# A change to a kernel

A Trainium2 kernel in Tile. Each change is traced through the code before it is run; then its result is given, and at the end why.

## The inputs

From the reference program:

~~~python
D_MODEL = 1024
BATCH = 1
SEQ = 256
DEPTH = 1
HEAD_DIM = 64
GRID_W = 64
NA_HEADS = 8
NA_WIN_ROWS = 8
NA_WIN_COLS = 16
NA_QCOL_BLOCK = 16
NA_KCOL_BLOCK = NA_QCOL_BLOCK + NA_WIN_COLS
DIL_CONFIGS = ((128, 1), (512, 4), (2048, 16))
DIL_HEADS_PER_GROUP = 4
DIL_N_GROUPS = len(DIL_CONFIGS)
DIL_QBLOCK = 64
ROT_DIM = HEAD_DIM // 4
ROPE_THETA = 500000.0
NA_WIDTH = NA_HEADS * HEAD_DIM
DIL_WIDTH = DIL_N_GROUPS * DIL_HEADS_PER_GROUP * HEAD_DIM
DIL_OUT_WIDTH = DIL_HEADS_PER_GROUP * HEAD_DIM
IN_WIDTH = 3 * NA_WIDTH + 3 * DIL_WIDTH + 2 * D_MODEL
PEER_HEADS = 8
PEER_NKEYS = 128
PEER_NEXPERTS = PEER_NKEYS * PEER_NKEYS
PEER_QDIM = 256
PEER_TOPK = 16
PEER_CHUNK = 256
PLE_DIM = 256
RMS_EPS = 1e-6
CHUNK = 64
Q_BLOCK = 128
MIX_WIDTH = D_MODEL
POOL_WIDTH = MIX_WIDTH // 2
POOL_WINDOWS = (2, 4, 8, 16)
POOL_GROUPS = len(POOL_WINDOWS)
POOL_GROUP_DIM = POOL_WIDTH // POOL_GROUPS
ATTN_WIDTH = MIX_WIDTH - POOL_WIDTH
DIFF_HEAD_DIM = 64
D_FF = 2816
EPS = 1e-6
def setup_inputs(seed=0):
    out = dict(first_inputs(seed))
    for name, value in second_inputs(seed + 1).items():
        if name != "x":
            out[name + "_2"] = value
    return out
def setup_inputs(seed=0):
    import zlib
    import numpy as np
    out = dict(_drawn_inputs(seed))
    spreads = {}
    factors = {'qk_norm_na': 3.072,
     'qk_norm_dil': 3.832,
     'norm_ple': 5.058,
     'lambda_q1_2': 2.919,
     'conv_b_2': 5.147,
     'pool_scale_2': 2.752,
     'attn_norm_g_2': 3.005,
     'norm_ffn_g_2': 3.534}
    for name, (base, spread) in spreads.items():
        noise = np.random.default_rng([zlib.crc32(name.encode()), seed]).standard_normal(out[name].shape)
        drawn = base * np.exp(spread * noise) if base else spread * noise
        out[name] = jnp.asarray(drawn.astype(out[name].dtype))
    for name, factor in factors.items():
        out[name] = (out[name] * factor).astype(out[name].dtype)
    return out
~~~

## The kernel

This version passes the check below. Parts that the changes do not touch are left out, as marked.

~~~python
from contextlib import ExitStack, contextmanager
import numpy as np
import concourse.bass as bass
import concourse.tile as tile
from concourse import mybir
from concourse._compat import with_exitstack
F32 = mybir.dt.float32
F32R = mybir.dt.float32r
F16 = mybir.dt.float16
BF = mybir.dt.bfloat16
I32 = mybir.dt.int32
U32 = mybir.dt.uint32
AF = mybir.ActivationFunctionType
OP = mybir.AluOpType
AX = mybir.AxisListType
PSUM = bass.MemoryType.PSUM
P = 128
S = 256
D = 1024
KD = D // P
# ... lines 21 to 23 left out
TOPK = 16
NROUTE = 48
NFIRST = 112
# ... lines 27 to 29 left out
TMIX = 3
# ... lines 31 to 34 left out
PD = 1
PE_ = 2
PF = 1
D0 = 1
D1 = 2
D2 = 2
D3 = 2
DP = 1
ROWAT = 1
# ... lines 44 to 59 stand in the diff
C_ID, C_BONE, C_INVF = 0, 128, 256
N_CONST = 257
ROW = [TOPK // (r + 1) for r in range(TOPK)]
OFF = [sum(ROW[:r]) for r in range(TOPK)]
NCAND = sum(ROW)
class HL:
    def __init__(self, hi, lo):
        self.hi, self.lo = hi, lo
    def __getitem__(self, i):
        return HL(self.hi[i], self.lo[i])
class Stream:
    def __init__(self, ctx, tc, nc, units, raw_bufs=4, part_bufs=3):
        self.tc, self.nc, self.units = tc, nc, units
        self.raw_bufs, self.ahead = raw_bufs, part_bufs - 1
        self.raw_pool = ctx.enter_context(tc.tile_pool(name="wraw", bufs=raw_bufs))
        self.part_pools = [ctx.enter_context(tc.tile_pool(name="wpart", bufs=part_bufs))]
        self.raw, self.part = {}, {}
        self.product = None
        self.loaded = self.split_to = self.used = 0
    def extend(self, ctx, bufs):
        self.part_pools.append(ctx.enter_context(self.tc.tile_pool(name="wpart2", bufs=bufs)))
        self.ahead += bufs
    def pieces(self, i, w):
        return [slice(0, w)] if i else [slice(0, w // 2), slice(w // 2, w)]
    def load(self, n):
        while self.loaded < min(n, len(self.units)):
            src = self.units[self.loaded]
            w = src.shape[1]
            r = self.raw_pool.tile([P, 1024], F32, name="wr", tag="wr")
            for c in self.pieces(self.loaded, w):
                self.nc.sync.dma_start(r[:, c], src[:, c])
            self.raw[self.loaded] = (r, w)
            self.loaded += 1
    def split(self, n):
        while self.split_to < min(n, len(self.units)):
            i = self.split_to
            self.load(i + 1)
            r, w = self.raw.pop(i)
            pool = self.part_pools[i % len(self.part_pools)]
            hi = pool.tile([P, 1024], F32R, name="wh", tag="wh")
            lo = pool.tile([P, 1024], F32R, name="wl", tag="wl")
            for c in self.pieces(i, w):
                self.last = [self.nc.scalar.activation(hi[:, c], r[:, c], AF.Copy).ins,
                             self.nc.vector.tensor_tensor(lo[:, c], r[:, c], hi[:, c].bitcast(F32), op=OP.subtract).ins]
            self.part[i] = HL(hi, lo)
            self.split_to += 1
            self.load(self.split_to + self.raw_bufs)
# ... lines 107 to 112 left out
    def get(self, ahead=None):
        i = self.used
        self.split(i + 1 + (self.ahead if ahead is None else ahead))
        self.used += 1
        return self.part.pop(i)
class Background:
    def __init__(self, stream):
        self.stream = stream
        self.jobs = []
        self.width = 1
    def add(self, gen):
        self.jobs.append(gen)
    def step(self, n=1):
        for _ in range(n):
            done = []
            for job in self.jobs[:self.width]:
                try:
                    with self.stream.first():
                        next(job)
                except StopIteration:
                    done.append(job)
            self.jobs = [j for j in self.jobs if j not in done]
    def drain(self):
        while self.jobs:
            self.step()
class Order:
# ... lines 139 to 143 left out
    def edge(self, after, before):
        info = mybir.DependencyInfo(mybir.DependencyClass.NoSync, mybir.DependencyReason.DATA)
        self.tc.add_manual_dep(after, before.name, info, reason="order")
# ... lines 147 to 168 left out
def pause(n):
    for _ in range(n):
        yield
def run(gen):
    for _ in gen:
        pass
@with_exitstack
def block_kernel(ctx, tc, nc, a, out, dbg=None):
    TT, TS, STT, ACT = nc.vector.tensor_tensor, nc.vector.tensor_scalar, nc.vector.scalar_tensor_tensor, nc.scalar.activation
    MM = nc.tensor.matmul
    def debug(name, ap):
        if dbg is not None and name in dbg:
            nc.sync.dma_start(dbg[name], ap)
    cst = ctx.enter_context(tc.tile_pool(name="cst", bufs=1))
    keep = ctx.enter_context(tc.tile_pool(name="keep", bufs=1))
    pmm = ctx.enter_context(tc.tile_pool(name="pmm", bufs=2, space=PSUM))
    ptr = ctx.enter_context(tc.tile_pool(name="ptr", bufs=2, space=PSUM))
    def even(pool, shape, name, dtype=F32, bufs=None):
        t = pool.tile([P, 512 // (4 if dtype in (F32, U32) else 2)], dtype, name=name, **({} if bufs is None else {"bufs": bufs}))
        n = int(np.prod(shape))
        v = t[:, :n]
        if len(shape) > 1:
            v = v.rearrange("p (a b) -> p a b", a=shape[0])
        return v
# ... lines 193 to 197 left out
    ident = cst.tile([P, P], F32, name="ident")
    nc.scalar.dma_start(ident, a["con"][:, :P])
    load_x(0)
    small = cst.tile([P, N_SMALL], F32, name="small")
# ... lines 202 to 215 left out
    cst.tile([P, 32], F32, name="room")
# ... lines 217 to 239 left out
    st = Stream(ctx, tc, nc, units, raw_bufs=4, part_bufs=3)
# ... lines 241 to 243 left out
    bg = Background(st)
    order = Order(tc, nc)
    hT = HL(keep.tile([P, KD, S], F32R, name="h_hi"), keep.tile([P, KD, S], F32R, name="h_lo"))
    def mm3(o, l, r, start, stop):
        MM(o, lhsT=l.hi, rhs=r.hi, start=start, stop=False)
        MM(o, lhsT=l.hi, rhs=r.lo, start=False, stop=False)
        st.product = MM(o, lhsT=l.lo, rhs=r.hi, start=False, stop=stop).ins
    def split(dst, src):
        ins = ACT(dst.hi, src, AF.Copy)
        TT(dst.lo, src, dst.hi.bitcast(F32), op=OP.subtract)
        return ins
    def even_odd(ap):
        return ap.rearrange("p (t n) -> p n t", t=2)
    def in_order(ap):
        return ap.rearrange("p (n t) -> p n t", t=2)
    def rms_rstd(pool, small_pool=None):
        if small_pool is not None or isinstance(pool, type):
            own = small_pool or pool
            ss, rstd = own.tile([P, 2, 2], F32, name="ss"), own.tile([P, 2], F32, name="rstd")
        else:
            ss, rstd = even(pool, (2, 2), "ss"), even(pool, (2,), "rstd")
# ... lines 265 to 276 left out
    class Norm:
# ... lines 278 to 298 left out
        def rest(self):
            self.transposes(1, 1)
            self.evacuate(1)
    def token_row(pool, rstd, ordered=False):
        dg = pool.tile([P, 2, P], F32, name="dg", bufs=1)
        for t in range(2):
            TS(dg[:, t, :], ident, rstd[:, t:t + 1], None, op0=OP.mult)
        p = ptr.tile([P, S], F32, name="row", tag="mm")
        MM(p, lhsT=ones, rhs=dg, start=True, stop=True)
        row = pool.tile([P, S], F32, name="row", bufs=1)
        if ordered:
            ACT(in_order(row), even_odd(p), AF.Copy)
        else:
            ACT(row, p, AF.Copy)
        return row
    def rescale(pool, row, dst, bufs=2):
        for k in range(0, KD, 2):
            r = pool.tile([P, 2, S], F32, name="rsc", bufs=bufs)
            TT(r, hT.hi[:, k:k + 2, :].bitcast(F32), hT.lo[:, k:k + 2, :].bitcast(F32), op=OP.add)
            TT(r, r, row[:, None, :].to_broadcast([P, 2, S]), op=OP.mult)
            split(dst[:, k:k + 2, :], r)
            yield
    def feature_unit(o, w, rhs, half=None):
        for i, k in enumerate(KORDER):
            if i == HOOK and half is not None:
                half()
            mm3(o, w[:, k * P:(k + 1) * P], rhs[:, k, :], i == 0, i == KD - 1)
    def new_acc():
        return [pacc.tile([P, 512], F32, name=f"acc{i}") for i in range(4)]
    def token_unit(acc, w, lhs, k, first, last):
        for t in range(2):
            for n in range(2):
                mm3(acc[2 * t + n], lhs[:, k, t * P:(t + 1) * P], w[:, n * 512:(n + 1) * 512], first, last)
    def finish(acc, lhs_k, add, norm=None, tokens_first=False):
        if norm is not None:
            order.begin()
        ws = [st.get(len(lhs_k) - 1 - i) for i in range(len(lhs_k))]
        quarters = [(t, n) for t in range(2) for n in range(2)] if tokens_first else [(t, n) for n in range(2) for t in range(2)]
        for b, (t, n) in enumerate(quarters):
            for i, w in enumerate(ws):
                l, k = lhs_k[i]
                mm3(acc[2 * t + n], l[:, k, t * P:(t + 1) * P], w[:, n * 512:(n + 1) * 512], False, i == len(ws) - 1)
            add(t, n)
            if len(st.part_pools) > 1:
                st.split(st.used + max(1, b))
            elif b in (1, 3):
                st.split(st.used + b // 2 + 1)
            if norm is not None and b:
                if b == 3:
                    norm.evacuate(0, slice(EARLY, 4))
# ... lines 349 to 360 stand in the diff
            c = slice(n * 512, (n + 1) * 512)
            TT(x[:, t, c], x[:, t, c], acc[2 * t + n], op=OP.add)
        return add
    with ExitStack() as ph:
        big = ph.enter_context(tc.tile_pool(name="b1", bufs=1))
        norm = Norm(G_MIX, second=ptr)
        for n in range(2):
            for t in range(2):
                if (t, n) != (1, 1):
                    norm.transposes(t, n)
            if n == 0:
                norm.evacuate(0)
# ... lines 373 to 375 left out
        mask = big.tile([P, 2, 512], BF, name="mask")
        with tc.tile_pool(name="mraw", bufs=1) as nr:
# ... lines 378 to 380 left out
            raw = nr.tile([P, P], F32, name="bones_raw")
            nc.sync.dma_start(raw, a["con"][:, C_BONE:C_BONE + P])
            ACT(bones, raw, AF.Copy)
        tiny = ph.enter_context(tc.tile_pool(name="t1", bufs=2))
        tiny.tile([P, 24], F32, name="room")
        wk = ph.enter_context(tc.tile_pool(name="w1", bufs=2))
# ... lines 387 to 393 left out
        psc = banks.enter_context(tc.tile_pool(name="psc", bufs=2, space=PSUM))
        def head_norm(raw, sq, dst, g0, rope):
            ss = ptr.tile([P, 2, S], F32, name="tr", tag="mm")
            MM(ss, lhsT=bones, rhs=sq.hi, start=True, stop=False)
            MM(ss, lhsT=bones, rhs=sq.lo, start=False, stop=True)
            yield
            rs = wk.tile([P, 2, S], F32, name="rs")
            ACT(rs, ss, AF.Ln, scale=1.0 / 64, bias=eps)
# ... lines 402 to 412 left out
        def scores():
            return psc.tile([P, 1024], F32, name="sc")
        def dilated(cj):
            yield from pause(PA)
            both = [scores() for _ in range(2)]
            ins = []
# ... lines 419 to 421 left out
            for qt in range(2):
                q = slice(qt * P, (qt + 1) * P)
                for g in range(3):
                    for h, sc in enumerate(both):
                        row = slice(64 * h, 64 * h + 64)
# ... lines 427 to 431 left out
            rest = [dilated_rest(2 * cj + h, sc) for h, sc in enumerate(both)]
# ... lines 433 to 435 left out
        def dilated_rest(j, sc):
            po, cj = 64 * (j % 2), j // 2
            row = slice(po, po + 64)
            mx = tiny.tile([P, 8], F32, name="mx")
            nc.vector.tensor_reduce(mx[:, 0:2], sc.rearrange("p (a b) -> p a b", a=2), axis=AX.X, op=OP.max)
            TS(mx[:, 2:4], mx[:, 0:2], -0.125, None, op0=OP.mult)
            pr = wk.tile([P, 2, 512], F32, name="pr", tag="pr")
# ... lines 443 to 466 left out
        def neighbourhood(hp):
            bias = wk.tile([P, 4, S], F32, name="pr", tag="pr")
# ... lines 469 to 471 left out
            sc = scores()
            ins = []
# ... lines 474 to 480 left out
            pr = bias.rearrange("p a b -> p (a b)")
            STT(pr, sc, 0.125, pr, op0=OP.mult, op1=OP.add)
            mx = tiny.tile([P, 12], F32, name="mxn")
# ... lines 484 to 508 left out
        for i, (c, n) in enumerate(((512, 512), (1024, 256), (0, 512))):
            ps = scores()
            per = 1024 // n
            for kk in range(KD // per):
# ... lines 513 to 519 left out
                if i == 0 and kk == 1:
                    rstd = rms_rstd(wk, tiny)
# ... lines 522 to 529 left out
        bg.width = WIDTH[0]
        late = ()
        for i in range(10):
            ps = pmm.tile([P, 2, S], F32, name="mm", tag="mm")
# ... lines 534 to 538 left out
            raw = wk.tile([P, 2, S], F32, name="raw", bufs=3)
# ... lines 540 to 543 left out
            split(sq, sf)
            if i < 6:
                cj, g = divmod(i, 3)
                jobs = [dilated(cj)] if g == 2 else []
                late = heads(raw, sq, qkd[:, :, 2 * g + cj, :], QK_DIL, True, jobs)
            else:
                late = heads(raw, sq, qka[:, :, i - 6, :], QK_NA, False, [neighbourhood(i - 6)])
        for i in range(8):
            ps = pmm.tile([P, 2, S], F32, name="mm", tag="mm")
            for j in range(2):
                feature_unit(ps[:, j, :], st.get(), hP)
                if i == 0 and j == LJ:
                    run(late)
                bg.step(STEPS[1])
            ACT(gates[:, 2 * i:2 * i + 2, :], ps, AF.Copy)
        bg.drain()
        banks.close()
        banks = ExitStack()
        pacc = banks.enter_context(tc.tile_pool(name="pacc", bufs=1, space=PSUM))
        with tc.issue_after(neighbourhood.last.ins):
            for i in range(4):
                ACT(gates[:, i::4, :], gates[:, i::4, :], AF.Sigmoid)
        def branch(c):
            w = st.get()
            ps = pmm.tile([P, 2, S], F32, name="mm", tag="mm")
            for k in range(4):
                mm3(ps[:, 0, :], w[:, k * P:(k + 1) * P], o_na[:, k, :], k == 0, k == 3)
            for k in range(2):
                mm3(ps[:, 1, :], w[:, (4 + k) * P:(5 + k) * P], o_dil[:, k, :], k == 0, k == 1)
            m = wk.tile([P, 2, S], F32, name="mg")
            TT(m, ps, gates[:, c::8, :], op=OP.mult)
            ms = wk.tile([P, S], F32, name="ms")
            TT(ms, m[:, 0, :], m[:, 1, :], op=OP.add)
            split(mT[:, c, :], ms)
        acc = new_acc()
        for k in range(TAIL):
            branch(k)
        for k in range(KD - TAIL):
            branch(k + TAIL)
            token_unit(acc, st.get(), mT, k, k == 0, False)
# ... lines 584 to 589 stand in the diff
        G = big.tile([P, NFIRST, S], F32, name="G")
        sel = big.tile([P, S // 4, 4, 4], F16, name="sel")
        iota2 = big.tile([P, NKEY, 2], F16, name="iota2")
        nc.gpsimd.iota(iota2, pattern=[[1, NKEY], [0, 2]], base=0, channel_multiplier=0, allow_small_or_imprecise_dtypes=True)
        work = G[:, 40:, :].rearrange("p a b -> p (a b)")
        used = [0]
        def scratch(n, shape=None, dtype=F32):
            v = work[:, used[0]:used[0] + n]
            used[0] += n
            if dtype != F32:
                v = v.bitcast(dtype)
            if shape is not None:
# ... lines 602 to 604 left out
        class Scratch:
            @staticmethod
            def tile(shape, dtype, name, bufs=1):
                return scratch(int(np.prod(shape[1:])) // (2 if dtype == BF else 1), tuple(shape[1:]) if len(shape) > 2 else None, dtype)
        qT = scratch(16 * S, (16, S))
        sS = [scratch(16 * NKEY, (16, NKEY)) for _ in range(2)]
# ... lines 611 to 613 left out
        vs = [scratch(256, (8, 2, TOPK)) for _ in range(2)]
        ixs = [scratch(256, (8, 2, TOPK), U32) for _ in range(2)]
        cand = scratch(8 * NCAND, (8, NCAND))
        fx = scratch(128, (2, TOPK, 8), F16)
        sc = scratch(128, (8, TOPK))
# ... lines 619 to 628 left out
        assert used[0] <= 72 * S
# ... lines 630 to 651 left out
        bg.width = 1
        for i in range(8):
            ps = pmm.tile([P, 2, S], F32, name="mm", tag="mm")
            for j in range(2):
# ... lines 656 to 658 left out
                else:
                    feature_unit(ps[:, j, :], st.get(0), hT, norm.rest)
                    rstd = rms_rstd(Scratch)
# ... lines 662 to 729 left out
        def gate_group(g, n):
# ... lines 731 to 742 left out
            for part, lo, hi in ((G, 0, NFIRST), (G2, NFIRST, NKEY)):
                m = min(max(n, lo), hi)
                if m > lo:
                    STT(part[:, :m - lo, sl], gates[:, lo:m], 1.0 / GSCALE, part[:, :m - lo, sl], op0=OP.mult, op1=OP.mult)
                if m < hi:
                    ACT(part[:, m - lo:, sl], gates[:, m:hi], AF.Copy, scale=1.0 / GSCALE)
        def slot(i):
            return G[:, i, :] if i < NFIRST else G2[:, i - NFIRST, :]
        done = 0
        for i in range(NKEY):
            ps = pacc.tile([P, 512], F32, name=f"acc{i % 6 - 2}") if i % 6 > 1 else pmm.tile([P, 512], F32, name="mm", tag="mm")
            ps = ps[:, :S]
            feature_unit(ps, st.get(), hP if i < 8 else hT)
            if i == 0:
                scores(7)
                for t in range(2):
                    bg.add(routing(t))
            if i == 2:
                for d, r in ((hT.hi, hP.hi), (hT.lo, hP.lo)):
                    ACT(d, r.bitcast(F32), AF.Copy)
            if i == 7:
                normed.close()
                G2 = ph.enter_context(tc.tile_pool(name="G2", bufs=1)).tile([P, NKEY - NFIRST, S], F32, name="G2")
            n = 4 * done
            if n:
                ge = wk.tile([P, S], F32, name="ge")
                ACT(ge[:, :n], ps[:, :n], AF.Gelu)
                TT(slot(i)[:, :n], slot(i)[:, :n], ge[:, :n], op=OP.mult)
            if n < S:
                ACT(slot(i)[:, n:], ps[:, n:], AF.Gelu)
            if i < NROUTE:
                bg.step(USTEP)
            else:
                bg.drain()
                goal = min(S // 4, (i + 1 - NROUTE) * (S // 4) // (NKEY - 3 - NROUTE))
                while done < goal:
                    gate_group(done, i + 1)
                    done += 1
        acc = new_acc()
        held = []
        for i in range(NKEY):
            if i % 2 == 0:
                av = wk.tile([P, 2, 2, S], F32R, name="av", tag="act")
                av = HL(av[:, 0], av[:, 1])
# ... lines 787 to 792 stand in the diff
        finish(acc, held, add_to_x(acc), norm)
        debug("x2", x)
# ... lines 795 to 847 stand in the diff
        pp = big.tile([P, 4, 512], F32, name="pp")
        def embed():
            praw = big.tile([P, 2, S], F32, name="praw")
            nc.sync.dma_start(praw, a["p"])
            pT = HL(big.tile([P, 2, S], F32R, name="p_h"), big.tile([P, 2, S], F32R, name="p_l"))
            split(pT, praw)
            wp = [st.get(1), st.get(1)]
            for i in range(4):
                t, n = divmod(i, 2)
                ps = pmm.tile([P, 512], F32, name="pp", tag="mm")
                for k in range(2):
                    mm3(ps, pT[:, k, t * P:(t + 1) * P], wp[k][:, n * 512:(n + 1) * 512], k == 0, k == 1)
                ACT(pp[:, i, :], ps, AF.Copy)
        acc = new_acc()
        sg = big.tile([P, 4, 512], F32, name="sg")
        rstd = None
        def begin():
            nonlocal rstd
# ... lines 866 to 872 stand in the diff
            TT(sg[:, i, :], sg[:, i, :], pp[:, i, :], op=OP.mult)
            TT(x[:, t, c], x[:, t, c], sg[:, i, :], op=OP.add)
        norm2 = Norm(G_MIX2, ordered=True)
        token_stage(acc, hT, range(KD), add, norm2, {0: begin, 3: embed}, TPLE)
        debug("x3", x)
    with ExitStack() as ph:
        big = ph.enter_context(tc.tile_pool(name="b4", bufs=1))
        wk = ph.enter_context(tc.tile_pool(name="w4", bufs=2))
        qk = big.tile([P, 2, 4, S], F32, name="qk")
        vp = big.tile([P, 2, 2, 512], F32, name="vp")
        mix = HL(big.tile([P, KD, S], F32R, name="mx_h"), big.tile([P, KD, S], F32R, name="mx_l"))
        def rope(raw, dst):
            r2 = wk.tile([P, 2, S], F32, name="r2")
            nc.vector.stream_shuffle(r2, raw, [i ^ 16 for i in range(32)])
            r1 = wk.tile([P, 2, S], F32, name="r1")
            TT(r1, raw, trig[:, 0:1, :].to_broadcast([P, 2, S]), op=OP.mult)
            TT(r2, r2, trig[:, 1:2, :].to_broadcast([P, 2, S]), op=OP.mult)
            TT(dst, r1, r2, op=OP.add)
        def differential(h):
            yield from pause(D0)
            base = psc.tile([P, 2, 512], F32, name="sc")
            ins = []
            for qt in range(2):
                e = P * (qt + 1)
                sc = base[:, :, qt * P:qt * P + e]
                for n in range(2):
                    po = 64 * n
                    ins.append(MM(sc[:, n, :], lhsT=qk[po:po + 64, 0, h, qt * P:(qt + 1) * P], rhs=qk[po:po + 64, 1, h, :e], start=qt == 0, stop=False))
            for qt in range(2):
                for n in range(2):
# ... lines 903 to 923 stand in the diff
            for kt in range(2):
                nc.tensor.transpose(p[:, 1 + kt, :], attn[1][:, 0, kt * P:(kt + 1) * P], ident)
            yield
            aT = wk.tile([P, 3, P], F32, name="aT")
            ACT(aT, p, AF.Copy)
            yield from pause(1 + D2)
            po_ = ptr.tile([P, 2, P], F32, name="tro", tag="mm")
            hc = slice(h * P, (h + 1) * P)
            MM(po_[:, 0, :], lhsT=aT[:, 0, :], rhs=vp[:, 0, 0, hc], start=True, stop=True)
            for kt in range(2):
                MM(po_[:, 1, :], lhsT=aT[:, 1 + kt, :], rhs=vp[:, 0, kt, hc], start=kt == 0, stop=kt == 1)
            yield
            s2 = even(wk, (4,), "s2")
            on = wk.tile([P, 2, P], F32, name="on")
            for qt in range(2):
                ACT(on[:, qt, :], po_[:, qt, :], AF.Square, accum_out=s2[:, qt:qt + 1])
            TS(s2[:, 0:2], s2[:, 0:2], 1.0 / P, EPS, op0=OP.mult, op1=OP.add)
            nc.gpsimd.tensor_tensor(s2[:, 2:4], s2[:, 0:2], mhalf, op=OP.pow)
            for qt in range(2):
                TS(on[:, qt, :], po_[:, qt, :], s2[:, 2 + qt:3 + qt], None, op0=OP.mult)
            yield from pause(1 + D3)
            p = ptr.tile([P, S], F32, name="trx", tag="mm")
# ... lines 946 to 954 stand in the diff
                MM(p, lhsT=vp[:, 1, t, g * P:(g + 1) * P], rhs=band[:, g, t, :], start=t == 0, stop=t == 1)
            yield
            dT = wk.tile([P, S], F32, name="dT")
            ACT(dT, p, AF.Copy)
            yield from pause(1 + DP)
# ... lines 960 to 1031 stand in the diff
        big = ph.enter_context(tc.tile_pool(name="b5", bufs=1))
        wk = ph.enter_context(tc.tile_pool(name="w5", bufs=2))
        fg = big.tile([P, D], F32, name="fg")
        nc.sync.dma_start(fg, a["final_g"].partition_broadcast(P))
        acc = new_acc()
        def up(j, g):
            ps = (ptr if j else pmm).tile([P, 1, S], F32, name="up", tag="mm")
            first = g == 0 and j == 0
            feature_unit(ps[:, 0, :], st.get(0 if first else None), hT, norm.rest if first else None)
            return ps[:, 0, :]
        def gated(g, pair):
            ys = []
            for j, ps in enumerate(pair):
                ct = j * NPAIR + g
                taps = [small[:, CONV_W + 3 * ct + i:CONV_W + 3 * ct + i + 1] for i in range(3)]
                u = wk.tile([P, S], F32, name=f"u{j}")
                TT(u, ps, row, op=OP.mult)
                y = wk.tile([P, S], F32, name=f"y{j}")
                ACT(y, u, AF.Identity, scale=taps[2], bias=small[:, CONV_B + ct:CONV_B + ct + 1])
                STT(y[:, 1:], u[:, :S - 1], taps[1], y[:, 1:], op0=OP.mult, op1=OP.add)
                STT(y[:, 2:], u[:, :S - 2], taps[0], y[:, 2:], op0=OP.mult, op1=OP.add)
                ys.append(y)
# ... lines 1054 to 1056 left out
            TT(even_odd(sm), in_order(sl), in_order(ys[1]), op=OP.mult)
            f = HL(wk.tile([P, 1, S], F32R, name="f_h", bufs=4), wk.tile([P, 1, S], F32R, name="f_l", bufs=4))
            split(f[:, 0, :], sm)
            return f
        pair, fs = None, []
        for g in range(NPAIR):
            one = up(0, g)
            if g == 0:
                rstd = rms_rstd(wk)
            if g == 1:
                row = token_row(wk, rstd, True)
            if g:
                fs.append(gated(g - 1, pair))
            pair = one, up(1, g)
# ... lines 1071 to 1076 left out
        held = [(f, 0) for f in fs[NPAIR - TAIL:]]
        order.close()
        ss = even(big, (2, 2), "ss_out")
        rstd = even(big, (2,), "rstd_out")
        ys = [wk.tile([P, D], F32, name="yo") for _ in range(2)]
        def add(t, n):
            add_to_x(acc)(t, n)
            c = slice(n * 512, (n + 1) * 512)
            junk = wk.tile([P, 512], BF, name="junk")
            ACT(junk, x[:, t, c], AF.Square, scale=1.0 / 32, accum_out=ss[:, t, n:n + 1])
            TT(ys[t][:, c], x[:, t, c], fg[:, c], op=OP.mult)
            if n == 0:
                return
            TS(ss[:, t, 0:1], ss[:, t, 0:1], ss[:, t, 1:2], EPS, op0=OP.add, op1=OP.add)
            nc.gpsimd.tensor_tensor(rstd[:, t:t + 1], ss[:, t, 0:1], mhalf[:, 0:1], op=OP.pow)
            for i in range(2) if t else ():
                TS(ys[i][:, :512], ys[i][:, :512], rstd[:, i:i + 1], None, op0=OP.mult)
                ACT(ys[i][:, 512:], ys[i][:, 512:], AF.Identity, scale=rstd[:, i:i + 1])
                for c in (slice(0, 512), slice(512, D)):
                    nc.sync.dma_start(out[i][:, c], ys[i][:, c])
        finish(acc, held, add, tokens_first=True)
        debug("x5", x)
    banks.close()
EVEN_ODD = np.concatenate([np.arange(0, S, 2), np.arange(1, S, 2)])
ROPE = np.tile(np.concatenate([np.arange(16) + o for o in (0, 32, 16, 48)]), 2)
# ... lines 1102 to 1104 left out
def _blocks(w, c=S):
    n, k = w.shape[1], 1024 // c
    return w.reshape(KD // k, k, P, n // c, c).transpose(3, 0, 2, 1, 4).reshape(n // c * (KD // k), P, k * c)
def _per_partition(v):
    return np.asarray(v).reshape(-1, P).T
def _arrays(i):
# ... lines 1111 to 1114 left out
    sp = np.split(w, np.cumsum([512, 512, 512, 768, 768, 768]), axis=1)
    qd, kd, qa, ka = (_cols(sp[i]) for i in (3, 4, 0, 1))
    pairs = [(qd[2 * g + c], kd[2 * g + c]) for c in range(2) for g in range(3)] + [(qa[c], ka[c]) for c in range(4)]
    d["w_q"] = np.stack([t for pair in pairs for t in pair])
    d["w_v"] = np.concatenate([_blocks(sp[5][:, :512], 512), _blocks(sp[5][:, 512:]), _blocks(sp[2], 512)])
    d["w_g"] = _cols(sp[6])
    d["w_br"] = np.concatenate([_cols(f["w_branch_na"][0]), _cols(f["w_branch_dil"][0])], axis=2)
    d["w_out"] = f["w_out"][0].reshape(KD, P, D)
    d["w_query"] = _cols(f["peer_w_query"][0])
    d["sub_keys"] = f["peer_sub_keys"][0].transpose(2, 0, 1)
    d["u"] = f["peer_expert_u"][0].reshape(P, P, KD, P).transpose(1, 3, 2, 0).reshape(P, P, D)
    d["v"] = f["peer_expert_v"][0].reshape(P, P, D).transpose(1, 0, 2)
    d["p"] = f["p"][0, 0][EVEN_ODD].T.reshape(2, P, S).transpose(1, 0, 2)
    d["w_ple"] = f["w_ple"][0].reshape(2, P, D)
# ... lines 1129 to 1135 stand in the diff
    d["w_down"] = f["w_down_2"][0].reshape(NPAIR, P, D)
    d["final_g"] = f["norm_final_g_2"]
    d["positions"] = f["positions_2"][0]
    d["lam"] = np.stack([f[f"lambda_{n}_2"][0] for n in ("q1", "k1", "q2", "k2")])
    cw = f["conv_w_2"][0].reshape(3, 2 * NPAIR, P).transpose(2, 1, 0).reshape(P, 6 * NPAIR)
    d["small"] = np.concatenate(
        [_per_partition(f[n]) for n in ("norm_mix", "norm_ffn", "norm_ple", "norm_mix_g_2", "norm_ffn_g_2")]
        + [np.concatenate([f[n][0], f[n][0]], axis=1).T for n in ("qk_norm_na", "qk_norm_dil")]
        + [_per_partition(f["pool_scale_2"]), _per_partition(f["attn_norm_g_2"]), cw, _per_partition(f["conv_b_2"])], axis=1)
    row, col = np.divmod(np.arange(S), 64)
    dr = row[None, :] - row[:, None] + 7
# ... lines 1147 to 1149 left out
    b = np.full((8, S, S), NEG, np.float32)
# ... lines 1151 to 1154 left out
    d["dil_mask"] = np.stack([np.concatenate([near[c], four[c, c], sixteen[c, c]], axis=1) for c in (slice(0, P), slice(P, S))], axis=1)
    d["dil_mask"] = d["dil_mask"].reshape(P, 1024).astype(np.float32)
    r = np.arange(P)
    d["chunk_mask"] = np.where(r[None, :] // 64 <= r[:, None] // 64, 0.0, NEG).astype(np.float32)
    band = np.zeros((4, S, S), np.float32)
    for g, wd in enumerate((2, 4, 8, 16)):
        for t in range(S):
            band[g, max(0, t - wd + 1):t + 1, t] = np.float32(1.0) / np.float32(min(t + 1, wd))
            band[g, t, t] -= np.float32(1.0)
    d["band"] = band[:, :, EVEN_ODD].reshape(4, 2, P, S).transpose(2, 0, 1, 3)
    inv = np.power(np.float32(500000.0), -np.arange(8, dtype=np.float32) * np.float32(2.0) / np.float32(16)).astype(np.float32)
    an = (EVEN_ODD.astype(np.float32)[None, :] * inv[:, None]).astype(np.float32)
    rot = np.zeros((P, 2, S), np.float32)
    rot[:, 0] = 1.0
    con = np.zeros((P, N_CONST), np.float32)
    con[:, C_ID:C_ID + P] = np.eye(P)
    for h in range(2):
        o = 64 * h
        con[o:o + 64, C_BONE + o:C_BONE + o + 64] = 1.0
        rot[o:o + 8, 0] = rot[o + 8:o + 16, 0] = np.cos(an)
        rot[o:o + 8, 1], rot[o + 8:o + 16, 1] = -np.sin(an), np.sin(an)
    con[:, C_INVF] = np.power(np.float32(10000.0), -(ROPE % 32 * 2).astype(np.float32) / np.float32(64)).astype(np.float32)
    con[:, C_INVF] *= np.where(ROPE < 32, -1, 1)
    d["con"], d["rot"] = con, rot
    d["rows"] = np.repeat(np.array([OFF, [0] + ROW[:-1], range(TOPK)], np.float32)[:, :, None], 8, axis=2)
    return {k: np.ascontiguousarray(v) for k, v in d.items()}
def kernel(**inputs):
# ... lines 1182 to 1188 stand in the diff
        block_kernel(tc, nc, a, out)
    r = run_bass_kernel_spmd(nc, [{f"in_{n}_dram": v for n, v in arrays.items()}], core_ids=[0])
    return r.results[0]["out_0_dram"].transpose(1, 0, 2).reshape(1, S, D)
~~~

## The check

Each version is built for the chip and then run in the instruction-level simulator with its race detector on. The run must end, and the outputs must be finite and agree with the reference within bounds. A version can fail by a data race, a semaphore race, a deadlock, NaN or inf, wrong values, a read of memory that it has not written, or a refusal by the build. The simulator fills memory that was never written with NaN and refuses most reads of bytes that still belong to an earlier tile. Tile gives a tile its slot at its first write; tiles of one tag take their slots in the order in which the code first writes them, while other ready work may be reordered; a deadlock over slots is found when the kernel is built.

## Change 1, to the kernel above

~~~diff
--- before.py
+++ after.py
@@ -44,16 +44,17 @@
 DSQ = ((0, 0),)
 EARLY = 4
 HOOK = 3
-ROW2 = 2
+ROW2 = 6
 KORDER = (0, 2, 1, 3, 4, 6, 5, 7)
 WARM = 8
 QSTEP = 2
 USTEP = 1
-STEPS = (2, 1, 2)
+STEPS = (2, 1, 2, 2)
 WIDTH = (3, 6)
 MIX_ORDER = (4, 5, 6, 0, 1, 2, 3, 7)
 GSCALE = 16384.0
 NPAIR = 22
+TABLES = 16
 G_MIX, G_FFN, G_PLE, G_MIX2, G_FFN2 = 0, 8, 16, 24, 32
 QK_NA, QK_DIL, P_SCALE, A_GAIN, CONV_W, CONV_B = 40, 42, 44, 48, 52, 184
 N_SMALL = 228
@@ -349,12 +350,17 @@
                 norm.transposes(*quarters[b - 1])
                 if b == 2:
                     norm.evacuate(0, slice(0, EARLY))
-    def token_stage(acc, lhs, ks, add, norm, then={}, tail=None):
+    def token_stage(acc, lhs, ks, add, norm, then={}, tail=None, before=None):
         tail = tail or TAIL
         for i, k in enumerate(ks[:-tail]):
+            if before is not None:
+                before(k)
             token_unit(acc, st.get(0 if i in then and not i else None), lhs, k, i == 0, False)
             if i in then:
                 then[i]()
+        if before is not None:
+            for k in ks[-tail:]:
+                before(k)
         finish(acc, [(lhs, k) for k in ks[-tail:]], add, norm)
     def add_to_x(acc):
         def add(t, n):
@@ -584,6 +590,60 @@
         norm = Norm(G_FFN)
         finish(acc, [(mT, k) for k in range(KD - TAIL, KD)], add_to_x(acc), norm)
         debug("x1", x)
+    tab = ctx.enter_context(tc.tile_pool(name="early", bufs=1))
+    trig = tab.tile([P, 2, S], F32, name="trig")
+    lam = even(tab, (8,), "lam")
+    lamc, ag = lam[:, 3:4], lam[:, 4:8]
+    lam_init = 0.8 - 0.6 * float(np.exp(-0.0))
+    cmb = even(tab, (P,), "cmb", BF)
+    def make_tables(room):
+        used = [0]
+        def temp(n):
+            used[0] += n
+            return room[:, used[0] - n:used[0]]
+        invf, posi, ang, rnd, wrap = temp(1), temp(S).bitcast(I32), temp(S), temp(S), temp(S)
+        lamr, lj, cm = temp(S).rearrange("p (a b) -> p a b", a=4), temp(64), temp(P)
+        nc.sync.dma_start(invf, a["con"][:, C_INVF:])
+        nc.sync.dma_start(posi, a["positions"].partition_broadcast(P))
+        nc.sync.dma_start(lamr, a["lam"].rearrange("a b -> (a b)").partition_broadcast(P))
+        nc.sync.dma_start(cm, a["chunk_mask"])
+        yield
+        nc.vector.tensor_copy(ang, posi)
+        yield
+        TS(ang, ang, invf, None, op0=OP.mult)
+        yield
+        TS(rnd, ang, float(np.float32(1.0 / (2.0 * np.pi))), None, op0=OP.mult)
+        TS(rnd, rnd, 12582912.0, None, op0=OP.add)
+        yield
+        TS(rnd, rnd, -12582912.0, None, op0=OP.add)
+        rest = 2.0 * np.pi
+        for bits in (3, 11, 19, None):
+            c = rest if bits is None else np.floor(rest * 2.0 ** (bits + 2)) / 2.0 ** (bits + 2)
+            rest -= c
+            STT(ang, rnd, -float(np.float32(c)), ang, op0=OP.mult, op1=OP.add)
+            yield
+        TS(rnd, ang, float(np.pi / 2), None, op0=OP.add)
+        TS(wrap, rnd, 3.1415925, -float(2 * np.pi), op0=OP.is_gt, op1=OP.mult)
+        yield
+        TT(rnd, rnd, wrap, op=OP.add)
+        yield
+        for i, r in enumerate((rnd, ang)):
+            TS(r, r, 3.1415925, -3.1415925, op0=OP.min, op1=OP.max)
+            yield
+        for i, r in enumerate((rnd, ang)):
+            ACT(trig[:, i, :], r, AF.Sin)
+        yield
+        for i in range(2):
+            STT(lj, lamr[:, 2 * i, :], 1.0, lamr[:, 2 * i + 1, :], op0=OP.mult, op1=OP.mult, accum_out=lam[:, i:i + 1])
+        yield
+        exp = ACT(lam[:, 0:2], lam[:, 0:2], AF.Exp)
+        yield
+        TT(lam[:, 2:3], lam[:, 0:1], lam[:, 1:2], op=OP.subtract)
+        TS(lam[:, 3:4], lam[:, 2:3], lam_init, None, op0=OP.add)
+        TS(ag, small[:, A_GAIN:A_GAIN + 4], 1.0 - lam_init, None, op0=OP.mult)
+        nc.vector.tensor_copy(cmb, cm)
+        with tc.issue_after(exp.ins):
+            nc.scalar.preload_act_table_set("sigmoid_and_others")
     with ExitStack() as ph:
         big = ph.enter_context(tc.tile_pool(name="b2", bufs=1))
         wk = ph.enter_context(tc.tile_pool(name="w2", bufs=2))
@@ -787,6 +847,9 @@
                 split(av, G[:, i:i + 2, :] if i < NFIRST else G2[:, i - NFIRST:i + 2 - NFIRST, :])
             if i < NKEY - TAIL:
                 token_unit(acc, st.get(), av, i % 2, i == 0, False)
+                if i == TABLES:
+                    bg.add(make_tables(G[:, :TABLES - 1, :].rearrange("p a b -> p (a b)")))
+                bg.step()
             else:
                 held.append((av, i % 2))
         norm = Norm(G_PLE, second=pmm)
@@ -795,53 +858,11 @@
     st.extend(ctx, 3)
     tables = ExitStack()
     tab = tables.enter_context(tc.tile_pool(name="tables", bufs=1))
-    trig = tab.tile([P, 2, S], F32, name="trig")
-    lam = even(tab, (4,), "lam")
-    lamc = lam[:, 3:4]
-    lam_init = 0.8 - 0.6 * float(np.exp(-0.0))
-    cmb = even(tab, (P,), "cmb", BF)
     band = tab.tile([P, 4, 2, S], F32, name="band")
     pw = tab.tile([P, 4, P], F32, name="pw")
-    def make_tables():
-        invf = even(tab, (1,), "invf")
-        nc.sync.dma_start(invf, a["con"][:, C_INVF:])
-        posi = tab.tile([P, S], I32, name="posi")
-        nc.sync.dma_start(posi, a["positions"].partition_broadcast(P))
-        ang = tab.tile([P, S], F32, name="ang")
-        nc.vector.tensor_copy(ang, posi)
-        TS(ang, ang, invf, None, op0=OP.mult)
-        rnd = tab.tile([P, S], F32, name="rnd")
-        TS(rnd, ang, float(np.float32(1.0 / (2.0 * np.pi))), None, op0=OP.mult)
-        TS(rnd, rnd, 12582912.0, None, op0=OP.add)
-        TS(rnd, rnd, -12582912.0, None, op0=OP.add)
-        rest = 2.0 * np.pi
-        for bits in (3, 11, 19, None):
-            c = rest if bits is None else np.floor(rest * 2.0 ** (bits + 2)) / 2.0 ** (bits + 2)
-            rest -= c
-            STT(ang, rnd, -float(np.float32(c)), ang, op0=OP.mult, op1=OP.add)
-        wrap = tab.tile([P, S], F32, name="wrap")
-        TS(rnd, ang, float(np.pi / 2), None, op0=OP.add)
-        TS(wrap, rnd, 3.1415925, -float(2 * np.pi), op0=OP.is_gt, op1=OP.mult)
-        TT(rnd, rnd, wrap, op=OP.add)
-        for i, r in enumerate((rnd, ang)):
-            TS(r, r, 3.1415925, -3.1415925, op0=OP.min, op1=OP.max)
-            sin = ACT(trig[:, i, :], r, AF.Sin)
-        debug("trig", trig)
-        lamr = tab.tile([P, 4, 64], F32, name="lamr")
-        nc.sync.dma_start(lamr, a["lam"].rearrange("a b -> (a b)").partition_broadcast(P))
-        lj = even(tab, (64,), "lj")
-        for i in range(2):
-            STT(lj, lamr[:, 2 * i, :], 1.0, lamr[:, 2 * i + 1, :], op0=OP.mult, op1=OP.mult, accum_out=lam[:, i:i + 1])
-        ACT(lam[:, 0:2], lam[:, 0:2], AF.Exp)
-        TT(lam[:, 2:3], lam[:, 0:1], lam[:, 1:2], op=OP.subtract)
-        TS(lam[:, 3:4], lam[:, 2:3], lam_init, None, op0=OP.add)
-        cm = tab.tile([P, P], F32, name="cm")
-        nc.sync.dma_start(cm, a["chunk_mask"])
-        nc.vector.tensor_copy(cmb, cm)
+    def load_tables():
         nc.sync.dma_start(band, a["band"])
         nc.sync.dma_start(pw, a["pool_w"])
-        with tc.issue_after(sin.ins):
-            nc.scalar.preload_act_table_set("sigmoid_and_others")
     with ExitStack() as ph:
         big = ph.enter_context(tc.tile_pool(name="b3", bufs=1))
         wk = ph.enter_context(tc.tile_pool(name="w3", bufs=2))
@@ -866,7 +887,7 @@
             order.end()
             norm.rest()
             rstd = rms_rstd(wk)
-            make_tables()
+            load_tables()
         def add(t, n):
             i, c = 2 * t + n, slice(n * 512, (n + 1) * 512)
             ACT(sg[:, i, :], acc[i], AF.Sigmoid, scale=rstd[:, t:t + 1])
@@ -903,21 +924,22 @@
                     ins.append(MM(base[:, n, 2 * qt * P:(2 * qt + 1) * P], lhsT=identb, rhs=cmb, start=False, stop=qt == 1))
             order.in_turn(ins)
             yield
-            attn = []
-            for qt in range(2):
-                e = P * (qt + 1)
-                sc = base[:, :, qt * P:qt * P + e]
-                mx = even(wk, (8,), "mxd")
-                nc.vector.tensor_reduce(mx[:, 0:2], sc, axis=AX.X, op=OP.max)
-                TS(mx[:, 2:4], mx[:, 0:2], -0.125, None, op0=OP.mult)
-                pr = wk.tile([P, 2, e], F32, name=f"prd{qt}")
+            attn = [wk.tile([P, 2, P * (qt + 1)], F32, name=f"prd{qt}") for qt in range(2)]
+            scs = [base[:, :, qt * P:qt * P + P * (qt + 1)] for qt in range(2)]
+            mx = even(wk, (16,), "mxd")
+            for qt in range(2):
+                nc.vector.tensor_reduce(mx[:, 2 * qt:2 * qt + 2], scs[qt], axis=AX.X, op=OP.max)
+            TS(mx[:, 4:8], mx[:, 0:4], -0.125, None, op0=OP.mult)
+            for qt in range(2):
                 for n in range(2):
-                    ACT(pr[:, n, :], sc[:, n, :], AF.Exp, scale=0.125, bias=mx[:, 2 + n:3 + n], accum_out=mx[:, 4 + n:5 + n])
-                nc.vector.reciprocal(mx[:, 6:8], mx[:, 4:6])
-                TT(mx[:, 7:8], mx[:, 7:8], lamc, op=OP.mult)
-                TS(pr[:, 1, :], pr[:, 1, :], mx[:, 7:8], None, op0=OP.mult)
-                STT(pr[:, 0, :], pr[:, 0, :], mx[:, 6:7], pr[:, 1, :], op0=OP.mult, op1=OP.subtract)
-                attn.append(pr)
+                    i = 2 * qt + n
+                    ACT(attn[qt][:, n, :], scs[qt][:, n, :], AF.Exp, scale=0.125, bias=mx[:, 4 + i:5 + i], accum_out=mx[:, 8 + i:9 + i])
+            yield
+            nc.vector.reciprocal(mx[:, 12:16], mx[:, 8:12])
+            for qt in range(2):
+                pr, r0, r1 = attn[qt], mx[:, 12 + 2 * qt:13 + 2 * qt], mx[:, 13 + 2 * qt:14 + 2 * qt]
+                TS(pr[:, 1, :], pr[:, 1, :], r1, lamc, op0=OP.mult, op1=OP.mult)
+                STT(pr[:, 0, :], pr[:, 0, :], r0, pr[:, 1, :], op0=OP.mult, op1=OP.subtract)
             yield from pause(1 + D1)
             p = ptr.tile([P, 3, P], F32, name="tra", tag="mm")
             nc.tensor.transpose(p[:, 0, :], attn[0][:, 0, :], ident)
@@ -946,9 +968,9 @@
             for qt in range(2):
                 nc.tensor.transpose(p[:, qt * P:(qt + 1) * P], on[:, qt, :], ident)
             yield
-            of = wk.tile([P, S], F32, name="of")
-            TS(even_odd(of), in_order(p), small[:, A_GAIN + h:A_GAIN + h + 1], 1.0 - lam_init, op0=OP.mult, op1=OP.mult)
-            split(mix[:, 4 + h, :], of)
+            hi, lo = (even_odd(m[:, 4 + h, :]) for m in (mix.hi, mix.lo))
+            ACT(hi, in_order(p), AF.Identity, scale=ag[:, h:h + 1])
+            STT(lo, in_order(p), ag[:, h:h + 1], hi.bitcast(F32), op0=OP.mult, op1=OP.subtract)
         def pooling(g):
             p = ptr.tile([P, S], F32, name="trp", tag="mm")
             for t in range(2):
@@ -960,72 +982,76 @@
             p = ptr.tile([P, S], F32, name="trq", tag="mm")
             MM(p, lhsT=pw[:, g, :], rhs=dT, start=True, stop=True)
             yield
-            of = wk.tile([P, S], F32, name="of")
-            TS(of, p, small[:, P_SCALE + g:P_SCALE + g + 1], None, op0=OP.mult)
-            split(mix[:, g, :], of)
-        def token_block(then={}):
-            ps = pmm.tile([P, 2, S], F32, name="mm", tag="mm")
+            scale = small[:, P_SCALE + g:P_SCALE + g + 1]
+            ACT(mix.hi[:, g, :], p, AF.Identity, scale=scale)
+            STT(mix.lo[:, g, :], p, scale, mix.hi[:, g, :].bitcast(F32), op0=OP.mult, op1=OP.subtract)
+        def value_block(then={}, hold=()):
+            ps = [pmm.tile([P, 512], F32, name="mm", tag="mm") for _ in range(2)]
             for k in range(KD):
-                if k % 4 == 0:
-                    w = st.get(0 if k in then else None)
+                if k % 2 == 0:
+                    w = st.get(0 if k in hold else None)
                 for t in range(2):
-                    hk = hT[:, k, t * P:(t + 1) * P]
-                    wc = w[:, k % 4 * S:(k % 4 + 1) * S]
-                    MM(ps[:, t, :], lhsT=hk.hi, rhs=wc.hi, start=(k == 0 and t == 0), stop=False)
-                    MM(ps[:, t, :], lhsT=hk.hi, rhs=wc.lo, start=False, stop=False)
-                    st.product = MM(ps[:, t, :], lhsT=hk.lo, rhs=wc.hi, start=False, stop=k == 7 and t == 1).ins
-                if k in then and then[k] is not None:
+                    mm3(ps[t], hT[:, k, t * P:(t + 1) * P], w[:, k % 2 * 512:(k % 2 + 1) * 512], k == 0, k == KD - 1)
+                if k in then:
                     then[k]()
-                if k % 4 == 3:
+                if k % 2:
                     bg.step(STEPS[2])
             return ps
-        def to_values(which, c, ps):
+        def to_values(which, ps):
             for t in range(2):
-                ACT(vp[:, which, t, c * S:(c + 1) * S], ps[:, t, :], AF.Identity, scale=rstd[:, t:t + 1])
+                ACT(vp[:, which, t, :], ps[t], AF.Identity, scale=rstd[:, t:t + 1])
         def begin2():
             nonlocal rstd
             norm2.rest()
             rstd = rms_rstd(wk)
         def rows2():
+            nonlocal row2
+            row2 = token_row(wk, rstd, True)
+        def columns2():
             nonlocal rstd
-            row = token_row(wk, rstd, True)
             p = ptr.tile([P, 2, P], F32, name="trr", tag="mm")
             for t in range(2):
-                nc.tensor.transpose(p[:, t, :], row[:, t * P:(t + 1) * P], ident)
+                nc.tensor.transpose(p[:, t, :], row2[:, t * P:(t + 1) * P], ident)
             rstd = even(wk, (2,), "rstdn")
             nc.vector.tensor_copy(rstd, p[:, :, 0])
-            TT(trig, trig, row[:, None, :].to_broadcast([P, 2, S]), op=OP.mult)
+            TT(trig, trig, row2[:, None, :].to_broadcast([P, 2, S]), op=OP.mult)
+        row2 = None
+        made = set()
+        def making(job, k):
+            yield from job
+            made.add(k)
+        def before(k):
+            bg.step(STEPS[3])
+            while k not in made:
+                bg.step()
         bg.width = WIDTH[1]
-        ps0 = token_block({0: None, HOOK - 1: begin2})
+        ps = value_block({HOOK - 1: begin2, ROW2: rows2}, (0, HOOK - 1))
         banks.close()
         banks = ExitStack()
         psc = banks.enter_context(tc.tile_pool(name="psc", bufs=2, space=PSUM))
-        ps1 = token_block({ROW2: rows2})
-        to_values(0, 0, ps0)
-        to_values(0, 1, ps1)
         for h in range(4):
-            ps = pmm.tile([P, 2, S], F32, name="mm", tag="mm")
+            pair = pmm.tile([P, 2, S], F32, name="mm", tag="mm") if h else psc.tile([P, 2, 2, S], F32, name="sc")[:, 0]
             for j in range(2):
-                feature_unit(ps[:, j, :], st.get(), hT)
+                feature_unit(pair[:, j, :], st.get(), hT)
+                if h == 0 and j == 0:
+                    columns2()
+                    to_values(0, ps)
                 bg.step(STEPS[2])
             raw = wk.tile([P, 2, S], F32, name="raw", bufs=3)
-            ACT(raw, ps, AF.Copy)
+            ACT(raw, pair, AF.Copy)
             rope(raw, qk[:, :, h, :])
-            bg.add(differential(h))
-        to_values(1, 0, token_block())
-        bg.add(pooling(0))
-        bg.add(pooling(1))
-        to_values(1, 1, token_block())
-        bg.add(pooling(2))
-        bg.add(pooling(3))
-        bg.drain()
+            bg.add(making(differential(h), 4 + h))
+        to_values(1, value_block())
+        for g in range(4):
+            bg.add(making(pooling(g), g))
         banks.close()
         banks = ExitStack()
         pacc = banks.enter_context(tc.tile_pool(name="pacc", bufs=1, space=PSUM))
         debug("mix", mix.hi.bitcast(F32))
         acc = new_acc()
         norm = Norm(G_FFN2, ordered=True)
-        token_stage(acc, mix, MIX_ORDER, add_to_x(acc), norm, tail=TMIX)
+        token_stage(acc, mix, MIX_ORDER, add_to_x(acc), norm, tail=TMIX, before=before)
+        assert not bg.jobs
         debug("x4", x)
     tables.close()
     with ExitStack() as ph:
@@ -1129,7 +1155,7 @@
     d["w_ple_gate"] = f["w_ple_gate"][0].reshape(KD, P, D)
     w2 = f["w_in_2"][0]
     d["w2_qk"] = _cols(w2[:, 512:1536].reshape(D, 8, P)[:, :, ROPE + np.arange(P) // 64 * 64].reshape(D, D)).reshape(2, 4, P, D).transpose(1, 0, 2, 3).reshape(8, P, D)
-    d["w2_vp"] = np.concatenate([_blocks(w2[:, 1536:]), _blocks(w2[:, :512])])
+    d["w2_vp"] = np.concatenate([_blocks(w2[:, 1536:], 512), _blocks(w2[:, :512], 512)])
     d["pool_w"] = f["pool_w_2"][0].transpose(1, 0, 2)
     d["w_o"] = f["w_o_2"][0].reshape(KD, P, D)
     d["w_up"] = _cols(f["w_up_2"][0])
@@ -1182,7 +1208,7 @@
     import concourse.bacc as bacc
     from concourse.bass_utils import run_bass_kernel_spmd
     arrays = _arrays(inputs)
-    nc = bacc.Bacc("TRN2", target_bir_lowering=False, num_devices=1)
+    nc = bacc.Bacc("TRN2", target_bir_lowering=False, num_devices=1, dynamic_dma_scratch_size=4096)
     a = {n: nc.dram_tensor(f"in_{n}_dram", v.shape, mybir.dt.from_np(v.dtype), kind="ExternalInput").ap() for n, v in arrays.items()}
     out = nc.dram_tensor("out_0_dram", (2, P, D), F32, kind="ExternalOutput").ap()
     with tile.TileContext(nc) as tc:
~~~

### Trace

1. The diff, hunk by hunk.
 - Constants: `ROW2 = 6`, a fourth `STEPS` entry of 2, `TABLES = 16`.
 - `token_stage` gains `before`, called per k and then for the tail.
 - A new pool `early` holds `trig`, `lam` and `cmb`; `make_tables(room)` becomes a generator.
 - The `v` loop adds it at i == 16 and steps the background.
 - The old `make_tables` goes; `load_tables` keeps the `band` and `pw` loads.
 - `differential`: one `mxd` tile of 16 columns and a new `yield`.
 - Its end and that of `pooling` write `mix.hi`/`mix.lo` straight from PSUM.
 - `value_block` replaces `token_block` and holds two `pmm` tiles; `rows2` is split; h = 0 uses a `psc` tile.
 - All four poolings are added together, and `bg.drain()` is replaced by `before`.
 - `w2_vp` goes to 512-wide blocks; the DMA scratch size is 4096.

2. `make_tables(G[:, :TABLES - 1, :]...)`: does the room suffice, and is it dead? The temps take 1 + 5·256 + 64 + 128 = 1473 words of 15·256 = 3840, that is slots 0 to 5 of `G`. Those were read by `split(av, G[:, i:i + 2, :]...)` at i = 0, 2, 4, before i = 16, and Tile orders the DMA writes after those reads. Every temp is written before it is read: `invf`, `posi`, `lamr`, `cm` by DMA, `ang` by the copy, `rnd` and `wrap` by TS, `lj` by STT. About 20 yields fit in the more than one hundred steps left. Closed.

3. `lam` has 8 columns: 0:2 sums, 2 difference, 3 `lamc`, 4:8 `ag`, all written in the job. `trig` and `cmb` sit in a pool on `ctx`, so they outlive `G`. The later rebinding of `tab` does not touch them. Closed.

4. Weight layout: `_blocks(w, 512)` gives two k per unit, four units per 512 columns, so 8 in all as before (2·2 + 2·2). `w[:, k % 2 * 512:...]` matches. Both `ps` tiles are one whole bank each, with start at k == 0. Closed.

5. `value_block` holds both `pmm` slots until `to_values(0, ps)`. Does anything between want `pmm`? `rows2` and `columns2` take `ptr`; the h = 0 pair takes `psc`, under the name "sc" that `differential` uses. Where `norm2.rest()` takes its bank is in lines left out. Nothing printed closes a circle here.

6. `mxd`: max 0:4, negated 4:8, sums 8:12, reciprocals 12:16, with i = 2·qt + n; r0 and r1 index 12 + 2qt and 13 + 2qt. TS takes two fp32 pointer scalars, which the Trainium skill's page on DVE scalar operands allows since they share a dtype. The PSUM-sourced STT has one PSUM tensor input, within the PSUM page's limit of one. Legal.

7. `banks.close()` now comes with jobs still open. Could a job call `psc.tile` afterwards? Nexts of `differential`: 1 pause; 2 scores; 3 Exp; 4 reciprocal, then pause(3) over 4, 5, 6; 7 `tra`; 8 `aT`, pause to 10; 11 `tro`; 12 `on`, pause to 14; 15 `trx`; 16 end. `value_block` gives 4·2 = 8 steps, so h = 3, added last, is past next 3. `psc` is finished with.

8. Which jobs remain at the poolings' start? Each h loop gives 4 steps. After the second `value_block`: h0 has had 20 (ended), h1 8 + 8 = 16 (ended), h2 12, h3 8. The list is then h2, h3, pooling 0 to 3: six jobs, and `WIDTH = (3, 6)` makes the width 6. All four poolings advance in lockstep.

9. Nexts of `pooling`: 1 writes `trp` (`ptr`, tag "mm", 2 slots); 2 writes `dT` (`wk`, 2 slots) by reading `trp`, then `pause(1 + DP)` yields at 2 and 3; 4 writes `trq` by reading `dT`; 5 writes `mix`. `before(4)` steps twice and finds 4 made; `before(5)` steps twice more. Traced order:
 - step 1: trp0, trp1, trp2, trp3 (h2 and h3 are in pauses, nexts 13 and 9);
 - step 2: dT0, dT1, dT2, dT3;
 - step 3: h2 writes `trx`, h3 writes `tro`;
 - step 4: trq0, trq1, trq2, trq3.

10. Can the slots satisfy this? h2's `tro` was read at its next 12 and h3's `tra` at its next 8, so both `ptr` slots are available. trp0 and trp1 take them. dT0 and dT1 take both `dT` slots and release trp0 and trp1. trp2 and trp3 then take the `ptr` slots; their only readers are dT2 and dT3. dT2 needs the slot of dT0, which is released after its last reader, `MM(p, lhsT=pw[:, g, :], rhs=dT...)` of trq0. trq0 needs a `ptr` slot, and both are held by trp2 and trp3.

11. Does any reordering open it? Tiles of one tag are first written in code order, so trq0 cannot pass trp2, trp3, `trx` or `tro`. `dT` has no `bufs` argument, so it has the pool's 2; `ptr` is created with `bufs=2` and every tile in it here carries `tag="mm"`. The circle trp2 → dT2 → dT0's release → trq0 → a `ptr` slot → trp2 stands. In the old code poolings 0 and 1 were added, a `token_block` stepped 2·2 = 4 times, tracing trq0 and trq1, and only then were 2 and 3 added; at most two `dT` were open at once.

12. `before` and its end: keys 4 to 7 and 0 to 3 all enter `made`, in the same next that ends the job, so `assert not bg.jobs` holds while tracing. Among DMAs, the scratch change touches only Pool-queue descriptors, and no printed DMA is issued from gpsimd.

13. Weighing: the table move, the layouts and the new operands hold. The slot circle of steps 9 to 11 follows from fixed counts on every schedule, and is met when the kernel is built, before any value is computed. The forecast is a deadlock over the `ptr` and `dT` slots.

Verdict before the run: it deadlocks (chance of passing: 6 in 100).

### Result

The version deadlocked.

~~~text
DeadlockException: Deadlock detected!
Tile dT_12336 (needed by I-12337, InstActivation from kernel.py::980) is waiting for a slot of tag 'dT' (without tag= or offset=, a tile's tag is its name) of pool 'w4' (bufs=2); all of that tag's slots are held by dT_12332, dT_12334.
Tile trx_12358 (needed by I-12359, InstMatmult from kernel.py::969) is waiting for a slot of tag 'mm' of pool 'ptr' (bufs=2); all of that tag's slots are held by trp_12326, trp_12329.
Tile wh_12432 (needed by I-12434, InstActivation from kernel.py::103) is waiting for a slot of tag 'wh' (without tag= or offset=, a tile's tag is its name) of pool 'wpart' (bufs=3); all of that tag's slots are held by wh_12195, wh_12269, wh_12383.
Tile wh_12450 (needed by I-12452, InstActivation from kernel.py::103) is waiting for a slot of tag 'wh' (without tag= or offset=, a tile's tag is its name) of pool 'wpart2' (bufs=3); all of that tag's slots are held by wh_12251, wh_12340, wh_12409.
Tile wr_12436 (needed by I-12437, InstDMACopy from kernel.py::91) is waiting for a slot of tag 'wr' (without tag= or offset=, a tile's tag is its name) of pool 'wraw' (bufs=4); all of that tag's slots are held by wr_12273, wr_12344, wr_12387, wr_12413.
If the tiles on a line above must be live at the same time, raise bufs= for their tag or give some of them another tag.
  line 1214, in kernel: with tile.TileContext(nc) as tc:
~~~

## Trying a fix

Steps 9 to 11 found it. dT_12336 is pooling 2's dT; dT_12332 and dT_12334 hold the slots. trx_12358 is h2's, queued behind trp_12326 and trp_12329, poolings 2 and 3. The wh and wr lines follow. Four lockstep poolings need four dT slots.

~~~diff
--- before.py
+++ after.py
@@ -977,5 +977,5 @@
                 MM(p, lhsT=vp[:, 1, t, g * P:(g + 1) * P], rhs=band[:, g, t, :], start=t == 0, stop=t == 1)
             yield
-            dT = wk.tile([P, S], F32, name="dT")
+            dT = wk.tile([P, S], F32, name="dT", bufs=4)
             ACT(dT, p, AF.Copy)
             yield from pause(1 + DP)
~~~

With four slots dT2 and dT3 need nothing from trq0, so they release trp2 and trp3; trx, tro and the four trq then pass through ptr in turn. The extra 2 KiB per partition in w4 equals what the removed of tile held there, and the old table temporaries are gone too. What remains is a value or race fault hidden behind the deadlock; the trace's other steps found none. Chance of passing: 88 in 100.

The patched version passed the check.

The passing run confirms that the fault was the slot circle and that no second one lay behind it in this check; the version was not run on a chip. The patch cures the fault, adds no order, keeps the lockstep and spends 2 KiB per partition of `w4`. "need four dT slots" is too strong: by the traced order a third slot already frees trp2 and opens the circle. Staggering the poolings is another place to mend. A third slot was not run.

## Why change 1 failed

The rule is this: tiles of one tag are first written in the order of the code, as given under the check, and a slot is free only after its tile's last access, which for `dT` and `trp` here is their last reader. A release that needs a later tile of a full tag closes a circle whenever that tag's holders wait on the same release.

The old code added two poolings and stepped `bg` four times in `token_block` before adding the next two, so at most two `dT` were open.

On a chip. The build stops while the instructions are being ordered, so no program exists and nothing reaches a chip.

The trace in hindsight. The forecast was right, by the real cause. Steps 9 to 11 decided it: step 9's order of `trp`, `dT` and `trx` is the one that the message bears out, with the waiting `trx` put before trq0.

One false count: step 2, "About 20 yields"; the printed `make_tables` yields 15 times. Its conclusion is unaffected.

Step 2's count of steps left rests on values of `NKEY` and `TAIL` that are left out. Step 5 left `norm2.rest()` open; the patched version keeps `value_block` unchanged and passes, so no circle lies there. Its run also bears out the table move, the block layout and the `mxd` columns for the simulator.

To carry over. When a change lets more jobs advance in lockstep than before, lay out each tag's first writes in traced order. Check whether a tile's release needs a later tile, of its own or another tag, whose slots are held by tiles waiting on the first.
